# A change to a kernel

A Trainium2 kernel in Tile. Each change is traced through the code before it is run; then its result is given, and at the end why.

## The inputs

From the reference program:

~~~python
D_MODEL = 1024
BATCH = 1
SEQ = 512
DEPTH = 2
GRID_W = 64
CTX_LEN = 256
ROPE_THETA = 10000.0
NORM_EPS = 1e-6
NEG = -1e30
BRANCH_WIDTH = D_MODEL // 2
N_BRANCH = 3
A_HEAD = 64
A_HEADS = BRANCH_WIDTH // A_HEAD
A_DECAY_LORA = 64
A_ICLR_LORA = 64
A_GN_EPS = 64e-5
A_SHIFT_COLS = 3 * BRANCH_WIDTH + 2 * A_DECAY_LORA + 2 * A_ICLR_LORA
B_HEADS = 8
B_NOPE = 64
B_ROPE = 32
B_QK = B_NOPE + B_ROPE
B_V = BRANCH_WIDTH // B_HEADS
B_Q_LORA = 256
B_KV_LORA = 128
B_PROJ_COLS = B_Q_LORA + B_KV_LORA + B_ROPE
Q_BLOCK = 128
C_HEAD = 64
C_HEADS = BRANCH_WIDTH // C_HEAD
C_KV_HEADS = 2
C_GROUP = C_HEADS // C_KV_HEADS
C_KV_WIDTH = C_KV_HEADS * C_HEAD
C_PROJ_COLS = BRANCH_WIDTH + 2 * C_KV_WIDTH
WINDOW = 128
W_BLOCK = 128
N_IN = IN_CUTS[-1] + N_BRANCH * D_MODEL
kernel_name = "hybrid_rwkv7_mla_swa_diffusion_block"
_first_inputs = setup_inputs
_narrow_inputs = setup_inputs
~~~

The reference program's inputs, by name, type and shape:

~~~text
x: float32 [1, 512, 1024]
c: float32 [1, 1024]
ctx: float32 [1, 256, 1024]
c_ctx: float32 [1024]
ada_w: float32 [2, 1024, 3072]
ada_b: float32 [2, 3072]
norm_g: float32 [2, 1024]
w_in: float32 [2, 1024, 7584]
a_mu_prev: float32 [2, 1792]
a_mu_next: float32 [2, 1792]
a_w0: float32 [2, 2, 512]
a_w_up: float32 [2, 2, 64, 512]
a_a0: float32 [2, 2, 512]
a_a_up: float32 [2, 2, 64, 512]
a_k_k: float32 [2, 512]
a_k_a: float32 [2, 512]
a_r_k: float32 [2, 8, 64]
a_gn_g: float32 [2, 512]
a_gn_b: float32 [2, 512]
b_q_ln: float32 [2, 256]
b_kv_ln: float32 [2, 128]
b_w_uq: float32 [2, 256, 768]
b_w_ukv: float32 [2, 128, 1024]
b_qn_g: float32 [2, 96]
b_kn_g: float32 [2, 96]
c_qn_g: float32 [2, 64]
c_kn_g: float32 [2, 64]
c_sink: float32 [2, 8]
w_branch_out: float32 [2, 3, 512, 1024]
w_out: float32 [2, 1024, 1024]
~~~

## The kernel

This version passes the check below. Parts that the changes do not touch are left out, as marked.

~~~python
import math
from contextlib import ExitStack, contextmanager
from itertools import chain
import numpy as np
import concourse.bass as bass
import concourse.tile as tile
from concourse import mybir
F32 = mybir.dt.float32
F32R = mybir.dt.float32r
BF16 = mybir.dt.bfloat16
AF = mybir.ActivationFunctionType
ALU = mybir.AluOpType
# ... lines 13 to 16 left out
T, NC, NL = 768, 256, 512
CTX, LAT = (0, NC), (NC, NL)
# ... lines 19 to 28 left out
PC = {}
# ... lines 30 to 35 left out
FC = {"bq": (0, 96), "bk": (96, 96), "cq": (192, 64), "ck": (256, 64), "sink": (320, 8)}
# ... lines 37 to 44 left out
def build(tc, A, out, dbg=None):
# ... lines 46 to 48 left out
    es = ExitStack()
    cpool = es.enter_context(tc.tile_pool(name="const", bufs=1))
    wpool = es.enter_context(tc.tile_pool(name="wts", bufs=2))
    spool = es.enter_context(tc.tile_pool(name="stage", bufs=2))
    gps = es.enter_context(tc.tile_pool(name="gps", bufs=2, space=PSUM))
    rps = es.enter_context(tc.tile_pool(name="rps", bufs=2, space=PSUM))
    dpool = es.enter_context(tc.tile_pool(name="scr", bufs=1, space=DRAM))
    bands = {}
    @contextmanager
    def band(b):
        keep, mine = tc.cur_priority, bands.get(b, b * 1000000)
        tc.cur_priority = mine
        yield
        bands[b] = tc.cur_priority
        tc.cur_priority = keep
    def mark(label):
        if dbg is not None:
            dbg.append((label, nc.next_id()))
# ... lines 67 to 83 left out
    S.activation(sc2, c2, AF.Tanh, scale=0.5)
# ... lines 85 to 104 left out
    def split_w(src, shape, tag, bufs=2, pool=wpool, fbufs=4, eng=G):
        w32 = pool.tile(shape, F32, tag=tag + "f", name=tag + "f", bufs=fbufs)
        WD.dma_start(w32.rearrange("p a f -> p (a f)") if len(shape) > len(src.shape) else w32, src)
        wh = pool.tile(shape, F32R, tag=tag + "h", name=tag + "h", bufs=bufs)
# ... lines 109 to 113 left out
    def gemm(src, nk, xh, xl, segs, wide=False):
        ps = [(rps.tile([P, 512], F32, tag="c", name="gc", bufs=CB) if wide and n == 512 else
               gps.tile([P, 512], F32, tag="g", name="g", bufs=GB))[:, 0:n] for (s0, n) in segs]
        for k0 in range(0, nk, 4):
            with band(SERVE):
                wh, wl = split_w(src[:, k0:k0 + 4, :], [P, 4, P], "w")
            for (s0, n), p in zip(segs, ps):
                for k in range(k0, k0 + 4):
                    for a, (wt, xt) in enumerate(((wh, xh), (wh, xl), (wl, xh))):
# ... lines 123 to 125 left out
    def ada(l, pp, mod, parts, eng):
        o, w = PC["ada_b"]
        for q in parts:
            ps = gps.tile([4, 512], F32, tag="m", name="modps", bufs=1)
            for k in range(KT):
                with band(SERVE):
                    wh, wl = split_w(A["ada_w"][l, q, k], [P, 4, P], "w", eng=eng)
                for i, wt in enumerate((wh, wl)):
                    mm(ps, sc4[:, k, :], wt.rearrange("p a f -> p (a f)"), start=(k == 0 and i == 0),
                       stop=(k == KT - 1 and i == 1))
                yield
# ... lines 137 to 143 left out
    def params(l):
# ... lines 145 to 148 left out
        D = {n: pp[:, o:o + w] for n, (o, w) in PC.items()}
        der = cpool.tile([P, 14 + 8 + 8 + 4 + 4], F32, tag="der", name="der", bufs=2)
        c0 = der[:, 0:14]
        V.tensor_tensor(c0, D["mup"], D["mun"], ALU.add)
        V.tensor_scalar(c0, c0, -1.0, 1.0, ALU.mult, ALU.add)
        V.tensor_scalar(der[:, 14:22], D["w0"], 0.5, None, ALU.mult)
        V.tensor_scalar(der[:, 22:30], D["a0"], 0.5, None, ALU.mult)
        V.tensor_scalar(der[:, 30:34], D["ka"], 0.5, None, ALU.mult)
        V.tensor_scalar(der[:, 34:38], D["ka"], -0.5, 1.0, ALU.mult, ALU.add)
        D.update(c0=c0, w0h=der[:, 14:22], a0h=der[:, 22:30], ka1=der[:, 30:34], ka0=der[:, 34:38])
        F = {n: fp[:, o:o + w] for n, (o, w) in FC.items()}
        return pp, D, F
    def psum_bcast(cols, tag="r"):
        return rps.tile([P, cols], F32, tag=tag, name="pr", bufs=RB)
    def head(l, xs, D, mod, hh, hl):
        gs = cpool.tile([P, KT, 2], F32, tag="gs", name="gs", bufs=2)
        V.tensor_scalar(gs, mod[:, 8:16, :], 1.0, None, ALU.add)
        V.tensor_tensor(gs, gs, D["norm_g"].unsqueeze(2).to_broadcast([P, KT, 2]), ALU.mult)
        with tc.tile_pool(name="headp", bufs=2) as hp:
            acc = hp.tile([P, T], F32, name="acc", bufs=1)
            for k in range(KT):
                if k == 0:
                    S.activation(acc, xs[:, k, :], AF.Square)
                else:
                    sq = hp.tile([P, T], F32, tag="sq", name="sq")
                    S.activation(sq, xs[:, k, :], AF.Square)
                    V.tensor_tensor(acc, acc, sq, ALU.add)
            rs = hp.tile([P, T], F32, name="rs", bufs=1)
            for (s0, n) in (LAT, CTX):
                ps = psum_bcast(n)
                mm(ps, ones, acc[:, s0:s0 + n])
                S.activation(rs[:, s0:s0 + n], ps, AF.Ln, bias=b_eps, scale=1.0 / DM)
            S.activation(rs, rs, AF.Exp, scale=-0.5)
            for k in range(KT):
                t = hp.tile([P, T], F32, tag="ht", name="ht")
                for i, (s0, n) in enumerate((LAT, CTX)):
# ... lines 185 to 191 left out
    BOTH = (LAT, CTX)
    def nat(ap, d, s0, n, rows=ALL):
# ... lines 194 to 196 left out
    def nat3(ap, d, s0, n, rows=ALL):
        return nat(ap, d, s0, n, rows).rearrange("p (c t) -> p c t", t=64)
    def zphase(l, D, hh, hl, last, DL):
        W = A["w_in"][l]
        segs_r = (LAT,) if last else BOTH
        def shifted(j, dst, segs):
            c0, mp, mn = D["c0"][:, j:j + 1], D["mup"][:, j:j + 1], D["mun"][:, j:j + 1]
            for (s0, n), p in zip(segs, gemm(W[j], KT, hh, hl, segs, True)):
                S.activation(dst[:, s0:s0 + n], p, AF.Copy, scale=c0)
# ... lines 206 to 209 left out
        with tc.tile_pool(name="zp", bufs=1, reuse_waits="tile") as rp:
# ... lines 211 to 221 left out
            for p in range(4):
                def c1(n, j=p):
                    return D[n][:, j:j + 1]
# ... lines 225 to 232 left out
                S.activation(sq, kT, AF.Square, scale=c1("kk"))
# ... lines 234 to 238 left out
                S.activation(rs, rs, AF.Ln, scale=float(2.0 ** 20))
                S.activation(rs, rs, AF.Exp, bias=b_kk, scale=-0.5)
# ... lines 241 to 244 left out
                for d, src in enumerate((vT, vr)):
# ... lines 246 to 257 left out
                for d in range(2):
                    dr = slice(64 * d, 64 * d + 64)
                    th = tmp()
                    for (s0, n) in BOTH:
                        ps = psum_bcast(n)
                        mm(ps, wl_sb[dr, 0, :], twd[dr, s0:s0 + n])
                        S.activation(nat(th, d, s0, n), ps, AF.Tanh, bias=c1("w0h", 4 * d + p), scale=0.5)
# ... lines 265 to 270 left out
                    S.activation(Ep[:, :, 1:65], cum3, AF.Exp, scale=-DECAY)
                    V.tensor_copy(DL[:, :, 2 * p + d], Ep[:, :, 64])
                    Em = big("Em", [P, NCH, 64])
                    S.activation(Em, cum3, AF.Exp, scale=DECAY)
                    tha = tmp()
                    for (s0, n) in BOTH:
                        ps = psum_bcast(n)
                        mm(ps, wl_sb[dr, 1, :], adt[dr, s0:s0 + n])
                        S.activation(tha[:, s0:s0 + n], ps, AF.Tanh, bias=c1("a0h", 4 * d + p), scale=0.5)
# ... lines 280 to 309 left out
    def rwkv(l, D, last, DL, B):
        segs_r = (LAT,) if last else BOTH
        with tc.tile_pool(name="rw", bufs=1, reuse_waits="tile") as rp:
            yo = rp.tile([P, 4, T], F32, name="yo")
            st = {"seen": set(), "S": None}
            def prepare(g):
                t = {"TT": rp.tile([P, NS, 8, 64], F32, tag="TT", name="TT")}
                for h in range(2):
                    with band(B + 2):
                        t[h] = rwkv_scores(l, last, rp, g, h, t["TT"])
                    if h == 0:
                        yield
                with band(B + 2):
                    t["YB"] = rwkv_inverse(l, rp, g, t["TT"])
                yield t
            p = prepare(0)
            next(p)
            now = next(p)
            for g in range(NG):
                after = prepare(g + 1) if g + 1 < NG else iter([None, None])
                for s in range(NS):
                    with band(B + 1):
                        rwkv_step(l, last, g, s, yo, st, DL, rp, now[s // 2], now["YB"])
                    if s == NS // 2 - 1:
                        next(after)
                now = next(after)
            with band(B + 1):
                mark('rwO'+str(l))
                for p in range(4):
                    for (s0, n) in segs_r:
                        ro = rp.tile([P, 3, 512], F32, tag="BK", name="ro", bufs=2)
                        readout(l, D, ro, p, yo, s0, n)
    def readout(l, D, ro, p, yo, s0, n):
        def c1(n_):
            return D[n_][:, p:p + 1]
        bv, gt, sq = (ro[:, i, 0:n] for i in range(3))
# ... lines 346 to 354 left out
        S.activation(sq, ps, AF.Ln, bias=b_gn, scale=1.0 / 64)
        S.activation(sq, sq, AF.Exp, scale=-0.5)
# ... lines 357 to 360 left out
    def rwkv_scores(l, last, rp, g, h, TT):
        def big(name, shape, bufs=2):
            return rp.tile(shape, F32, tag=name, name=name, bufs=bufs)
        mark('rwD'+str(l))
# ... lines 365 to 383 left out
        mark('rwS'+str(l))
        TR = big("TR", [P, HS, 8, 2, 64])
        BKs = big("BKs", [P, HS, 2, 8, 64])
        for s in range(HS):
            has_r = i0 + s >= r0
            sT = HS * h + s
            for q in range(2):
                pds = slice(4 * q, 4 * q + 4)
                pss = [rps.tile([P, 4, P], F32, tag="r", name="scps", bufs=RB) for _ in range(2)]
                for j in range(4):
                    for par, rows in enumerate(halves):
# ... lines 395 to 399 left out
                for par, rows in enumerate(halves):
# ... lines 401 to 406 left out
            pss = [rps.tile([P, 8, 64], F32, tag="r", name="bkp", bufs=RB) for _ in range(2)]
            for pd in range(8):
                for par, rows in enumerate(halves):
# ... lines 410 to 413 left out
    def rwkv_inverse(l, rp, g, TT):
        mark('rwI'+str(l))
        half = [rp.tile([P, 2048], F32, tag="BK", name="inv", bufs=2) for _ in range(2)]
# ... lines 417 to 433 left out
        mark('rwL'+str(l))
# ... lines 435 to 454 left out
    def rwkv_step(l, last, g, s4, yo, st, DL, rp, parts, YB):
# ... lines 456 to 459 left out
        mark('rwC'+str(l))
        if True:
            i = g * NS + s4
            has_r = i >= r0
            if i == 0:
                for par, rows in enumerate(halves):
# ... lines 466 to 472 left out
            for pd in range(8):
                for par, rows in enumerate(halves):
# ... lines 475 to 484 left out
            if not last_step:
                Sp = rps.tile([P, 8, 64], F32, tag="c", name="Sp", bufs=CB)
                for pd in range(8):
                    for par, rows in enumerate(halves):
# ... lines 489 to 496 left out
            if has_r:
                Yp = rps.tile([P, 8, 64], F32, tag="r", name="Yp", bufs=RB)
                for pd in range(8):
                    if i > 0:
                        for par, rows in enumerate(halves):
                            mm(Yp[rows, pd, :], S0[rows, pd, :], AR[rows, 1, pd, s, :], start=(pd == 0),
                               stop=False, skip_group_check=True)
                for pd in range(8):
                    for par, rows in enumerate(halves):
# ... lines 506 to 515 left out
    def proj(l, hh, hl, j, dst, segs, kind):
        t = spool.tile([P, T], F32, tag="st", name="st", bufs=2)
        ps = gemm(A["w_in"][l][j], KT, hh, hl, segs)
        with band(SERVE):
            for (s0, n), p in zip(segs, ps):
                sl = slice(s0, s0 + n)
                if kind == "raw":
                    S.copy(t[:, sl], p)
                else:
                    S.activation(t[:, sl], p, AF.Tanh, scale=0.5)
                    if kind == "silu":
                        V.scalar_tensor_tensor(t[:, sl], t[:, sl], 1.0, p, ALU.add, ALU.mult)
            s0 = segs[-1][0]
            DMA.dma_start(dst[:, s0:T], t[:, s0:T])
    def gate_out(l, slot, y, segs):
        for (s0, n) in segs:
            g = spool.tile([P, 512], F32, tag="gt", name="gt", bufs=2)
# ... lines 533 to 538 stand in the diff
        q = w // 4
        t1 = ap.tile([P, nh * w], F32, tag="rp1", name="rp1", bufs=2)
        t2 = ap.tile([P, nh * w], F32, tag="rp2", name="rp2", bufs=2)
        a1 = t1[:, 0:nh * w].rearrange("p (h f) -> p h f", f=w)
        a2 = t2[:, 0:nh * w].rearrange("p (h a b i) -> p h a b i", h=nh, a=2, b=2)
        V.tensor_tensor(a1, x, cos.unsqueeze(1).to_broadcast([P, nh, w]), ALU.mult)
        x5 = x.rearrange("p h (a b i) -> p h a b i", a=2, b=2)
        s4 = sin.rearrange("p (a b i) -> p a b i", a=2, b=2)
        for b in range(2):
            V.tensor_tensor(a2[:, :, :, b, :], x5[:, :, :, 1 - b, :],
                            s4[:, :, b, :].unsqueeze(1).to_broadcast([P, nh, 2, q]), ALU.mult)
        V.tensor_tensor(x, a1, t2[:, 0:nh * w].rearrange("p (h f) -> p h f", f=w), ALU.add)
# ... lines 551 to 564 stand in the diff
            return gps.tile([P, 512], F32, tag="g", name="mps", bufs=GB)
        return rps.tile([P, 512], F32, tag="r", name="mps", bufs=RB)
    def row_max(ps, mx):
        V.tensor_reduce(mx, ps, AX.X, ALU.max)
    def max_rows(mx, r0, nt, row, out):
        rows = slice(r0, r0 + nt)
        ps = rps.tile([P, P], F32, tag="c", name="mxp", bufs=CB)
        mm(ps[rows], mx, ident)
        V.tensor_scalar(row[rows], ps[rows], -1.0, None, ALU.mult)
        V.tensor_tensor(out.rearrange("p (t q) -> p t q", q=P),
                        row[rows].bitcast(F32).unsqueeze(1).to_broadcast([nt, nt, P]),
                        ident[rows, rows].unsqueeze(2).to_broadcast([nt, nt, P]), ALU.mult)
    def probs(ap, st, n, scale, acc, first):
        hi = ap.tile([P, 512], F32R, tag="ph", name="ph", bufs=3)[:, 0:n]
        lo = ap.tile([P, 512], F32R, tag="pl", name="pl", bufs=3)[:, 0:n]
        e = acc if first else ap.tile([P, 512], F32, tag="pe", name="pe", bufs=3)[:, 0:n]
        S.activation(e, st, AF.Exp, scale=scale)
        S.copy(hi, e)
        V.tensor_tensor(lo, e, hi.bitcast(F32), ALU.subtract)
        if not first:
            G.tensor_tensor(acc, acc, e, ALU.add)
        return hi, lo
    def normalise(ap, yps, acc, n, y):
        h = n // 2
        tb = ap.tile([P, 256], F32, tag="tb", name="tb", bufs=2)[:, 0:h]
        lo, hi = slice(0, 64), slice(64, 128)
        S.copy(tb[lo], yps[hi, 0:h])
# ... lines 592 to 597 stand in the diff
        rec = ap.tile([P, 256], F32, tag="rec", name="rec", bufs=2)[:, 0:h]
        V.reciprocal(rec, sps)
        V.tensor_tensor(y[:, 0:h], tb[lo], rec[lo], ALU.mult)
        V.tensor_tensor(y[:, h:n], tb[hi], rec[hi], ALU.mult)
    def value_sums(n):
# ... lines 603 to 609 stand in the diff
        with tc.tile_pool(name="mla", bufs=1, reuse_waits="tile") as ap:
            qt = ap.tile([P, 6, 8, 96], F32, name="qt")
            kt = ap.tile([P, 6, 8, 96], F32, name="kt")
            vh = ap.tile([P, 6, 8, 2, 64], F32R, name="vh")
            with tc.tile_pool(name="mlap", bufs=1, reuse_waits="tile") as pp:
                krt = pp.tile([P, 6, 32], F32, name="krt")
                cqh = pp.tile([P, 3, T], F32R, name="cqh")
                cql = pp.tile([P, 3, T], F32R, name="cql")
                rawt = pp.tile([P, 3, T], F32, name="rawt")
                krr = pp.tile([32, T], F32, name="krr")
                DMA.dma_start(krr, zb_d[l][3][0:32, :])
                for j in (2, 0, 1):
# ... lines 622 to 627 left out
                for (j0, nj, g) in ((2, 1, "kvln"), (0, 2, "qln")):
                    segs = (LAT,) if (last and j0 == 0) else both
                    for (s0, n) in segs:
# ... lines 631 to 637 left out
                        S.activation(rs[:, 0:n], ps, AF.Ln, bias=b_eps, scale=1.0 / (nj * P))
                        S.activation(rs[:, 0:n], rs[:, 0:n], AF.Exp, scale=-0.5)
                        for j in range(nj):
                            V.scalar_tensor_tensor(rawt[:, j0 + j, sl], rawt[:, j0 + j, sl], D[g][:, j:j + 1],
                                                   rs[:, 0:n], ALU.mult, ALU.mult)
                            S.copy(cqh[:, j0 + j, sl], rawt[:, j0 + j, sl])
                            V.tensor_tensor(cql[:, j0 + j, sl], rawt[:, j0 + j, sl], cqh[:, j0 + j, sl].bitcast(F32),
                                            ALU.subtract)
                skr = pp.tile([P, 6], F32, name="skr")
                sq = pp.tile([P, 512], F32, tag="sqs", name="sqs", bufs=2)
                s3 = sq[:, 0:192].rearrange("p (t f) -> p t f", f=32)
                S.activation(s3, krt, AF.Square)
                V.tensor_reduce(skr, s3, AX.X, ALU.add)
# ... lines 651 to 657 stand in the diff
        hs = slice(4 * g, 4 * g + 4)
        ss = ap.tile([P, 2, 6, 4], F32, tag="ss", name="ss", bufs=2)
        for t in range(6):
            ts_ = slice(t * P, (t + 1) * P)
            if t >= tq0:
                ps = rps.tile([P, 384], F32, tag="r", name="qps", bufs=RB)
                n_ = 0
                for k in range(2):
                    for (a, w) in ((cqh, wqh), (cqh, wql), (cql, wqh)):
                        mm(ps, a[:, k, ts_], w[:, k * 384:(k + 1) * 384], start=(n_ == 0), stop=(n_ == 5))
                        n_ += 1
# ... lines 669 to 671 left out
                V.tensor_tensor(qt[:, t, hs], ps.rearrange("p (h f) -> p h f", f=96), bc_h(F["bq"], 4, 96), ALU.mult)
            ps = rps.tile([P, 512], F32, tag="c", name="kvps", bufs=CB)
            for n_, (a, w) in enumerate(((cqh, wkh), (cqh, wkl), (cql, wkh))):
                mm(ps, a[:, 2, ts_], w, start=(n_ == 0), stop=(n_ == 2))
# ... lines 676 to 679 left out
            V.tensor_tensor(kt[:, t, hs, 0:64], ps[:, 0:256].rearrange("p (h f) -> p h f", f=64),
                            bc_h(F["bk"][:, 0:64], 4, 64), ALU.mult)
            G.tensor_tensor(kt[:, t, hs, 64:96], krt[:, t:t + 1, :].to_broadcast([P, 4, 32]),
                            bc_h(F["bk"][:, 64:96], 4, 32), ALU.mult)
            v3 = ps[:, 256:512].rearrange("p (h f) -> p h f", f=64)
            S.copy(vh[:, t, hs, 0, :], v3)
            V.tensor_tensor(vh[:, t, hs, 1, :], v3, vh[:, t, hs, 0, :].bitcast(F32), ALU.subtract)
        if tq0:
            rsqrt_small(ap, ss[:, 0, tq0:6, :], 1.0 / 96)
            rsqrt_small(ap, ss[:, 1], 1.0 / 96)
        else:
            rsqrt_small(ap, ss, 1.0 / 96)
        cosb = C["cosb"].rearrange("p (t f) -> p t f", t=4)
        sinb = C["sinb"].rearrange("p (t f) -> p t f", t=4)
        for t in range(6):
            for i, x in enumerate((qt, kt)):
                if i == 0 and t < tq0:
                    continue
# ... lines 698 to 704 stand in the diff
        khs = [ap.tile([P, T], F32R, name=f"kh{i}") for i in range(2)]
# ... lines 706 to 712 stand in the diff
            ql = ap.tile([96, T], F32R, tag="ql", name="ql", bufs=2)
            for x, xh, xl, t0 in ((kt, kh, kl, 0), (qt, qh, ql, tq0)):
                for ta, tb in ((0, 2), (2, 6)):
                    if ta < t0:
                        continue
                    ps = rps.tile([96, (tb - ta) * P], F32, tag="c", name="trp", bufs=CB)
                    for t in range(ta, tb):
                        TE.transpose(ps[:, (t - ta) * P:(t - ta + 1) * P], x[:, t, hd, :], ident)
# ... lines 721 to 734 stand in the diff
            max_rows(mx[:, 0, tq0:6], 96, nt, row, qh[xr, tq0 * P:T])
            heads[hd] = kh, kl, qh, ql
        def attend(hd):
            kh, kl, qh, ql = heads[hd]
            par = hd % 2
            if par == 0:
                ys[hd // 2] = ap.tile([P, T], F32, tag="y", name="ymla", bufs=2)
            y = ys[hd // 2]
            acc = ap.tile([P, T], F32, tag="acc", name="acc", bufs=2)
            sums = {}
            def values(k, s0, n, hi, lo, nk):
                if k == 0:
                    sums[s0] = value_sums(n)
                for pt in (hi, lo):
# ... lines 749 to 755 stand in the diff
                now = []
                for (s0, n) in segs:
                    if k >= 2 and s0 == 0:
                        continue
                    sl = slice(s0, s0 + n)
                    st = rps.tile([P, 512], F32, tag="r", name="stp", bufs=RB)[:, 0:n]
                    mm(st, kh[0:xr.stop, ks], qh[0:xr.stop, sl], stop=False)
                    mm(st, kl[:, ks], qh[0:96, sl], start=False, stop=False)
                    mm(st, kh[0:96, ks], ql[:, sl], start=False)
                    now.append((k, s0, n) + probs(ap, st, n, scale, acc[:, sl], k == 0) + (6 if s0 else 2,))
                for a in late:
                    values(*a)
                late = now
                yield
# ... lines 770 to 778 stand in the diff
        with tc.tile_pool(name="gqa", bufs=1, reuse_waits="tile") as ap:
            KA = ap.tile([P, 2, T], F32R, name="KA")
            QA = ap.tile([P, 8, T], F32R, name="QA")
            KB = ap.tile([P, 2, 2, T], F32R, name="KB")
            QB = ap.tile([P, 8, T], F32R, name="QB")
            vh = ap.tile([P, 6, 2, 2, 64], F32R, name="vh")
            sink8 = ap.tile([P, 8], F32, name="sink8")
            V.tensor_scalar(sink8, F["sink"], 1.0 / scale, None, ALU.mult)
# ... lines 787 to 793 stand in the diff
        raw = ap.tile([P, 6, T], F32, name="raw")
        for j in (4, 5, 0, 1, 2, 3):
            s0 = NC if (last and j < 4) else 0
            DMA.dma_start(raw[:, j, s0:T], zb_d[l][4 + j][:, s0:T])
        qt = ap.tile([P, 6, 8, 64], F32, name="qt")
        kt = ap.tile([P, 6, 2, 64], F32, name="kt")
        ssq = ap.tile([P, 6, 8], F32, name="ssq")
        ssk = ap.tile([P, 6, 2], F32, name="ssk")
        for t in range(6):
            ts_ = slice(t * P, (t + 1) * P)
            if t >= tq0:
# ... lines 805 to 811 left out
                V.tensor_tensor(qt[:, t], p3, bc_h(F["cq"], 8, 64), ALU.mult)
# ... lines 813 to 820 left out
            V.tensor_tensor(kt[:, t], k3, bc_h(F["ck"], 2, 64), ALU.mult)
            S.copy(vh[:, t, :, 0, :], v3)
            V.tensor_tensor(vh[:, t, :, 1, :], v3, vh[:, t, :, 0, :].bitcast(F32), ALU.subtract)
        rsqrt_small(ap, ssq[:, tq0:6], 1.0 / 64)
# ... lines 825 to 827 left out
        for t in range(6):
            V.tensor_tensor(kt[:, t], kt[:, t], ssk[:, t, :].unsqueeze(2).to_broadcast([P, 2, 64]), ALU.mult)
            if t >= 2:
                rope(ap, t, kt[:, t], cosc[:, t - 2], sinc[:, t - 2], 2, 64)
            if t >= tq0:
                V.tensor_tensor(qt[:, t], qt[:, t], ssq[:, t, :].unsqueeze(2).to_broadcast([P, 8, 64]), ALU.mult)
                if t >= 2:
                    rope(ap, t, qt[:, t], cosc[:, t - 2], sinc[:, t - 2], 8, 64)
        for ta, tb in ((0, 2), (2, 6)):
            sl = slice(ta * P, tb * P)
            ps = rps.tile([P, (tb - ta) * P], F32, tag="r", name="ktp", bufs=RB)
            for t in range(ta, tb):
                TE.transpose(ps[:, (t - ta) * P:(t - ta + 1) * P], kt[:, t].rearrange("p h f -> p (h f)"), ident)
            for kv in range(2):
                src = ps[64 * kv:64 * kv + 64]
                S.copy(KA[0:64, kv, sl], src)
                for par, rows in enumerate((slice(64, 128), slice(0, 64))):
                    S.copy(KB[rows, par, kv, sl], src)
                own = slice(64 * kv, 64 * kv + 64)
                for par, rows in enumerate((slice(0, 64), slice(64, 128))):
                    V.tensor_tensor(KB[rows, par, kv, sl], src, KB[own, 1 - kv, kv, sl].bitcast(F32), ALU.subtract)
            if ta < tq0:
                continue
            for pr in range(4):
                ps = rps.tile([P, (tb - ta) * P], F32, tag="r", name="qtp", bufs=RB)
                for t in range(ta, tb):
                    TE.transpose(ps[:, (t - ta) * P:(t - ta + 1) * P],
                                 qt[:, t, 2 * pr:2 * pr + 2, :].rearrange("p h f -> p (h f)"), ident)
                for par in range(2):
                    own = slice(64 * par, 64 * par + 64)
                    oth = slice(64 - 64 * par, 128 - 64 * par)
                    S.copy(QB[own, 2 * pr + par, sl], ps[own])
# ... lines 860 to 870 stand in the diff
            for t in range(tq0, 6):
                keys = [k for k in (t - 1, t, t + 1) if 2 <= k < 6] if t >= 2 else []
                qs = slice(t * P, (t + 1) * P)
                for i, (k0, n) in enumerate([(0, 256)] + ([(keys[0] * P, len(keys) * P)] if keys else [])):
                    b = max_tile(last)[:, 0:n]
                    edges = [((k - keys[0]) * P, 1 if k < t else 2) for k in keys if k != t] if i else []
                    mm(b, QA[0:64, hd, qs], KA[0:64, kv, k0:k0 + n], stop=not edges, skip_group_check=bool(edges))
                    for e, (o_, w) in enumerate(edges):
# ... lines 879 to 885 stand in the diff
            row = ap.tile([P, P], F32R, tag="row", name="row", bufs=2)
            max_rows(mx[:, 0, tq0:6], 64, nt, row, QA[xr, hd, tq0 * P:T])
            er = ap.tile([P, P], F32, tag="er", name="er", bufs=2)
            S.activation(er[xr], row[xr].bitcast(F32), AF.Exp, bias=F["sink"][xr, hd:hd + 1], scale=scale)
            es = ap.tile([P, T], F32, tag="es", name="es", bufs=2)
            G.tensor_tensor(es[xr, tq0 * P:T].rearrange("p (t q) -> p t q", q=P),
                            er[xr].unsqueeze(1).to_broadcast([nt, nt, P]),
                            ident[xr, xr].unsqueeze(2).to_broadcast([nt, nt, P]), ALU.mult)
            sinks[hd] = es
        def attend(hd):
            kv, par = hd // 4, hd % 2
            if par == 0:
                ys[hd // 2] = ap.tile([P, T], F32, tag="y", name="ygqa", bufs=2)
            y = ys[hd // 2]
            acc = ap.tile([P, T], F32, tag="acc", name="acc", bufs=2)
            sums = {}
            def values(k, g0, s0, n, hi, lo, nk):
                if k == 0:
                    sums[g0] = value_sums(n)
                o = sums[g0][:, s0 - g0:s0 - g0 + n]
                for pt in (hi, lo):
                    mm(o, vh[:, k, kv].rearrange("p s f -> p (s f)"), pt, start=(k == 0 and pt is hi),
                       stop=(k == nk - 1 and pt is lo), skip_group_check=True)
# ... lines 909 to 915 stand in the diff
                now = []
                for (g0, n) in segs:
                    if k >= 2 and g0 == 0:
                        continue
                    s0, s1 = (g0, g0 + n) if k < 2 else (max(2, k - 1) * P, min(6, k + 2) * P)
                    n = s1 - s0
                    st = rps.tile([P, 512], F32, tag="r", name="stp", bufs=RB)[:, 0:n]
                    edges = [(t * P - s0, 1 if t < k else 2) for t in range(s0 // P, s1 // P) if t != k] if k >= 2 else []
                    mm(st, KA[0:xr.stop, kv, ks], QA[0:xr.stop, hd, s0:s1], stop=False, skip_group_check=bool(edges))
                    mm(st, KB[:, par, kv, ks], QB[:, hd, s0:s1], start=False, stop=not edges,
                       skip_group_check=bool(edges))
                    for e, (o_, w) in enumerate(edges):
                        mm(st[:, o_:o_ + P], win[:, 0], win[:, w], start=False, stop=(e == len(edges) - 1),
                           skip_group_check=True)
                    now.append((k, g0, s0, n) + probs(ap, st, n, scale, acc[:, s0:s1], k == 0) + (6 if g0 else 2,))
                for a in late:
                    values(*a)
                late = now
                yield
# ... lines 935 to 942 stand in the diff
        with band(SERVE):
            for j in range(4):
                for (s0, n) in segs:
                    sl = slice(s0, s0 + n)
                    yt = tp.tile([P, 512], F32, tag="ygt", name="ygt", bufs=2)
                    DMA.dma_start(yt[:, 0:n], yg_d[l][4 * n_ + j][:, sl])
# ... lines 949 to 954 stand in the diff
                    th = tp.tile([P, 512], F32, tag="zt", name="zt", bufs=3)[:, 0:n]
                    DMA.dma_start(th, th_zg[l][8 * n_ + j][:, s0:s0 + n])
                    V.scalar_tensor_tensor(th, th, 1.0, p_, ALU.add, ALU.mult)
                    put(j, s0, n, th)
    def early(l, n_, tp, segs):
        def put(j, s0, n, t):
            if n_:
                m0 = tp.tile([P, 512], F32, tag="m0", name="m0", bufs=2)[:, 0:n]
# ... lines 963 to 969 stand in the diff
            gh = tp.tile([P, 24, 2], F32, name="gh")
            V.tensor_scalar(gh, mod, 0.5, None, ALU.mult)
            mh = tp.tile([P, KT, T], F32R, name="mh")
            ml = tp.tile([P, KT, T], F32R, name="ml")
            def put(j, s0, n, t):
                sl = slice(s0, s0 + n)
                m0 = tp.tile([P, 512], F32, tag="m0", name="m0", bufs=3)[:, 0:n]
                DMA.dma_start(m0, m_d[l][j][:, sl])
# ... lines 978 to 984 stand in the diff
                for (s0, n), p_ in zip(segs, ps):
                    sl = slice(s0, s0 + n)
                    xo = tp.tile([P, 512], F32, tag="zt", name="xo", bufs=3)
                    DMA.dma_start(xo[:, 0:n], xsrc[:, j, sl])
                    i = 0 if s0 == LAT[0] else 1
                    dst = xs[:, j, sl] if not last else xo[:, 0:n]
                    V.scalar_tensor_tensor(dst, p_, gh[:, 16 + j, i:i + 1], xo[:, 0:n], ALU.mult, ALU.add)
                    if last:
                        DMA.dma_start(out[:, j, :], dst)
                    else:
                        DMA.dma_start(x_d[:, j, sl], dst)
    xctx = ExitStack()
    xp = xctx.enter_context(tc.tile_pool(name="xs", bufs=1, side="right"))
# ... lines 998 to 1001 left out
    mark('ada0')
    mods = [cpool.tile([P, 24, 2], F32, name=f"mod{l}") for l in range(2)]
    for _ in ada(0, pars[0][0], mods[0], range(4), V):
        pass
    side = chain(ada(0, pars[0][0], mods[0], range(4, 6), G), ada(1, pars[1][0], mods[1], range(6), G))
    for l in range(2):
        last = l == 1
        mod = mods[l]
        pp, D, F = pars[l]
        segs = (LAT,) if last else BOTH
        B = 10 * l
        hctx = ExitStack()
        hpool = hctx.enter_context(tc.tile_pool(name="h", bufs=1))
# ... lines 1015 to 1017 left out
        def fill(j, dst, sg, kind):
            proj(l, hh, hl, j, dst, sg, kind)
            for _ in zip(range(3), side):
                pass
        with band(B):
            mark(f'head{l}')
            head(l, xs, D, mod, hh, hl)
            xctx.close()
            mark(f'zph{l}')
            zphase(l, D, hh, hl, last, DL)
        with band(B + 4):
            for j in range(3):
                mark(f'zb{l}')
                fill(T_CQ + j, zb_d[l][j], (LAT,) if last and j < 2 else BOTH, "raw")
            mark(f'zb{l}')
            fill(T_KR, zb_d[l][3], BOTH, "raw")
            for j in range(4):
                mark(f'gA{l}')
                fill(T_GA + j, g_d[l][j], segs, "silu")
        rwkv(l, D, last, DL, B)
        with band(B + 4):
            for j in range(4):
                mark(f'gB{l}')
                fill(T_GB + j, g_d[l][4 + j], segs, "silu")
        with band(B + 4):
            for j in range(6):
                mark(f'zc{l}')
                fill(T_ZC + j, zb_d[l][4 + j], (LAT,) if last and j < 4 else BOTH, "raw")
            for j in range(4):
                mark(f'gC{l}')
                fill(T_GC + j, g_d[l][8 + j], segs, "silu")
        def gates():
            with band(B + 4):
# ... lines 1051 to 1071 stand in the diff
                xp = xctx.enter_context(tc.tile_pool(name="xs", bufs=1, side="right"))
                xs = xp.tile([P, KT, T], F32, name="xs")
            mark(f'tail{l}')
            tail(l, mod, last, xs)
    es.close()
def constants():
    f = np.float32
    cst = np.zeros((P, NCST), f)
    def put(n, a):
        o, w = CC[n]
        cst[:, o:o + w] = a
    i = np.arange(P)
    blk = (i[:, None] // 64 == i[None, :] // 64).astype(f)
    put("ident", np.eye(P, dtype=f))
    put("bones", blk)
    put("ones", 1.0)
    put("center", np.eye(P, dtype=f) - blk / f(64))
    j = np.arange(64)
    put("ms", ((i % 64)[:, None] < j[None, :]).astype(f))
    put("mi", ((i % 64)[:, None] <= j[None, :]).astype(f))
    put("sum4", (np.arange(2)[None, :] == i[:, None] % 2).astype(f))
# ... lines 1093 to 1095 left out
    for rot, c, s in ((32, "cosb", "sinb"), (64, "cosc", "sinc")):
# ... lines 1097 to 1102 left out
        for n, t in ((c, ct), (s, st)):
            put(n, t.reshape(4, P, rot).transpose(1, 0, 2).reshape(P, -1))
# ... lines 1105 to 1151 left out
~~~

## The check

Each version is built for the chip and then run in the instruction-level simulator with its race detector on. The run must end, and the outputs must be finite and agree with the reference within bounds. A version can fail by a data race, a semaphore race, a deadlock, NaN or inf, wrong values, a read of memory that it has not written, or a refusal by the build. The simulator fills memory that was never written with NaN and refuses most reads of bytes that still belong to an earlier tile. Tile gives a tile its slot at its first write; tiles of one tag take their slots in the order in which the code first writes them, while other ready work may be reordered; a deadlock over slots is found when the kernel is built.

## Change 1, to the kernel above

~~~diff
--- before.py
+++ after.py
@@ -533,6 +533,9 @@
             DMA.dma_start(g[:, 0:n], g_d[l][slot][:, s0:s0 + n])
             V.scalar_tensor_tensor(g[:, 0:n], g[:, 0:n], 0.5, y[:, s0:s0 + n], ALU.mult, ALU.mult)
             DMA.dma_start(yg_d[l][slot][:, s0:s0 + n], g[:, 0:n])
+    def gated(*a):
+        gate_out(*a)
+        yield
     def bc_h(ap, nh, w):
         return ap.unsqueeze(1).to_broadcast([P, nh, w])
     def rope(ap, tt, x, cos, sin, nh, w):
@@ -551,14 +554,24 @@
     def rsqrt_small(ap, x, scale):
         S.activation(x, x, AF.Ln, bias=b_eps, scale=scale)
         S.activation(x, x, AF.Exp, scale=-0.5)
-    def turns(n, prepare, attend):
+    def turns(n, prepare, attend, later, filler):
         for _ in prepare(0):
             pass
         for hd in range(n):
             ahead = prepare(hd + 1) if hd + 1 < n else iter(())
-            for _ in attend(hd):
+            for i, _ in enumerate(attend(hd)):
                 next(ahead, None)
+                if i == 1:
+                    for x in later:
+                        for _ in x:
+                            pass
+                    later.clear()
+                if i == 3:
+                    next(filler, None)
             for _ in ahead:
+                pass
+        for x in later:
+            for _ in x:
                 pass
     def max_tile(last):
         if last:
@@ -592,6 +605,7 @@
         S.copy(tb[hi], yps[lo, h:n])
         V.tensor_tensor(tb[lo], tb[lo], yps[lo, 0:h], ALU.add)
         V.tensor_tensor(tb[hi], tb[hi], yps[hi, h:n], ALU.add)
+        yield
         sps = rps.tile([P, 256], F32, tag="c", name="sps", bufs=CB)[:, 0:h]
         mm(sps[lo], ones[:, 0:64], acc[:, 0:h])
         mm(sps[hi], ones[:, 0:64], acc[:, h:n])
@@ -603,7 +617,7 @@
         if n == 512:
             return gps.tile([P, 512], F32, tag="m", name="yps", bufs=1)
         return rps.tile([P, 512], F32, tag="c", name="ypc", bufs=CB)[:, 0:n]
-    def mla(l, D, F, last):
+    def mla(l, D, F, last, filler):
         both = (LAT, CTX)
         scale = 96 ** -0.5
         tq0 = 2 if last else 0
@@ -651,7 +665,7 @@
                 for g in range(2):
                     mla_project(l, F, pp, g, cqh, cql, krt, skr, qt, kt, vh, tq0)
             with tc.tile_pool(name="mlah", bufs=1, reuse_waits="tile") as hp:
-                mla_heads(l, last, hp, qt, kt, vh, scale, tq0)
+                mla_heads(l, last, hp, qt, kt, vh, scale, tq0, filler)
     def mla_project(l, F, ap, g, cqh, cql, krt, skr, qt, kt, vh, tq0):
         wqh, wql = split_w(A["w_uq"][l, g].rearrange("p k f -> p (k f)"), [P, 768], "wu", 1, ap, 1)
         wkh, wkl = split_w(A["w_ukv"][l, g], [P, 512], "wk", 1, ap, 1)
@@ -698,7 +712,7 @@
                 V.tensor_tensor(x[:, t, hs], x[:, t, hs], ss[:, i, t, :].unsqueeze(2).to_broadcast([P, 4, 96]), ALU.mult)
                 if t >= 2:
                     rope(ap, t, x[:, t, hs, 64:96], cosb[:, t - 2], sinb[:, t - 2], 4, 32)
-    def mla_heads(l, last, ap, qt, kt, vh, scale, tq0):
+    def mla_heads(l, last, ap, qt, kt, vh, scale, tq0, filler):
         nt = 6 - tq0
         xr = slice(96, 96 + nt)
         segs = (LAT,) if last else (LAT, CTX)
@@ -706,7 +720,7 @@
         qhs = [ap.tile([P, T], F32R, name=f"qh{i}") for i in range(2)]
         for kh in khs:
             S.copy(kh[xr, :], ones[xr, 0:1].to_broadcast([nt, T]))
-        heads, ys = {}, {}
+        heads, ys, later = {}, {}, []
         def prepare(hd):
             kh, qh = khs[hd % 2], qhs[hd % 2]
             kl = ap.tile([96, T], F32R, tag="kl", name="kl", bufs=2)
@@ -721,14 +735,14 @@
                     sl = slice(ta * P, tb * P)
                     S.copy(xh[0:96, sl], ps)
                     V.tensor_tensor(xl[:, sl], ps, xh[0:96, sl].bitcast(F32), ALU.subtract)
-                yield
+            yield
             mx = ap.tile([P, 2, 6], F32, tag="mx", name="mx", bufs=2)
             for t in range(tq0, 6):
                 for i, (k0, n) in enumerate(((0, 384), (384, 384)) if t >= 2 else ((0, 256),)):
                     b = max_tile(last)[:, 0:n]
                     mm(b, qh[0:96, t * P:(t + 1) * P], kh[0:96, k0:k0 + n])
                     row_max(b, mx[:, i, t:t + 1])
-                if t != 0:
+                if t in (3, 5):
                     yield
             V.tensor_tensor(mx[:, 0, 2:6], mx[:, 0, 2:6], mx[:, 1, 2:6], ALU.max)
             row = ap.tile([P, P], F32R, tag="row", name="row", bufs=2)
@@ -749,7 +763,8 @@
                     mm(sums[s0], vh[:, k, hd].rearrange("p s f -> p (s f)"), pt, start=(k == 0 and pt is hi),
                        stop=(k == nk - 1 and pt is lo))
                 if k == nk - 1:
-                    normalise(ap, sums[s0], acc[:, s0:s0 + n], n, y[64 * par:64 * par + 64, s0:s0 + n])
+                    later.append(normalise(ap, sums[s0], acc[:, s0:s0 + n], n, y[64 * par:64 * par + 64, s0:s0 + n]))
+                    next(later[-1])
             late = []
             for k in range(6):
                 ks = slice(k * P, (k + 1) * P)
@@ -770,9 +785,9 @@
             for a in late:
                 values(*a)
             if par:
-                gate_out(l, 4 + hd // 2, y, segs)
-        turns(8, prepare, attend)
-    def gqa(l, D, F, last):
+                later.append(gated(l, 4 + hd // 2, y, segs))
+        turns(8, prepare, attend, later, filler)
+    def gqa(l, D, F, last, filler):
         both = (LAT, CTX)
         scale = 64 ** -0.5
         tq0 = 2 if last else 0
@@ -787,7 +802,7 @@
             with tc.tile_pool(name="gqap", bufs=1, reuse_waits="tile") as pp:
                 gqa_prepare(l, F, last, pp, KA, KB, QA, QB, vh, tq0)
             with tc.tile_pool(name="gqah", bufs=1, reuse_waits="tile") as hp:
-                gqa_heads(l, F, last, hp, KA, KB, QA, QB, vh, sink8, scale, tq0)
+                gqa_heads(l, F, last, hp, KA, KB, QA, QB, vh, sink8, scale, tq0, filler)
     def gqa_prepare(l, F, last, ap, KA, KB, QA, QB, vh, tq0):
         for kv in range(2):
             S.copy(KA[64:64 + 6 - tq0, kv], ones[64:64 + 6 - tq0, 0:1].to_broadcast([6 - tq0, T]))
@@ -860,11 +875,11 @@
                     S.copy(QA[0:64, 2 * pr + par, sl], ps[own])
                     V.tensor_tensor(QB[oth, 2 * pr + par, sl], ps[own], QB[own, 2 * pr + par, sl].bitcast(F32),
                                     ALU.subtract)
-    def gqa_heads(l, F, last, ap, KA, KB, QA, QB, vh, sink8, scale, tq0):
+    def gqa_heads(l, F, last, ap, KA, KB, QA, QB, vh, sink8, scale, tq0, filler):
         nt = 6 - tq0
         xr = slice(64, 64 + nt)
         segs = (LAT,) if last else (LAT, CTX)
-        ys, sinks = {}, {}
+        ys, sinks, later = {}, {}, []
         def prepare(hd):
             kv = hd // 4
             mx = ap.tile([P, 2, 6], F32, tag="mx", name="mx", bufs=2)
@@ -879,7 +894,7 @@
                         mm(b[:, o_:o_ + P], win[:, 0], win[:, w], start=False, stop=(e == len(edges) - 1),
                            skip_group_check=True)
                     row_max(b, mx[:, i, t:t + 1])
-                if t != 0:
+                if t in (3, 5):
                     yield
             V.tensor_tensor(mx[:, 0, 2:6], mx[:, 0, 2:6], mx[:, 1, 2:6], ALU.max)
             V.tensor_scalar(mx[:, 0, tq0:6], mx[:, 0, tq0:6], sink8[:, hd:hd + 1], None, ALU.max)
@@ -909,7 +924,8 @@
                 if k == nk - 1:
                     g1 = NC if g0 == 0 else T
                     G.tensor_tensor(acc[xr, g0:g1], acc[xr, g0:g1], sinks[hd][xr, g0:g1], ALU.add)
-                    normalise(ap, sums[g0], acc[:, g0:g1], g1 - g0, y[64 * par:64 * par + 64, g0:g1])
+                    later.append(normalise(ap, sums[g0], acc[:, g0:g1], g1 - g0, y[64 * par:64 * par + 64, g0:g1]))
+                    next(later[-1])
             late = []
             for k in range(6):
                 ks = slice(k * P, (k + 1) * P)
@@ -935,8 +951,8 @@
             for a in late:
                 values(*a)
             if par:
-                gate_out(l, 8 + hd // 2, y, segs)
-        turns(8, prepare, attend)
+                later.append(gated(l, 8 + hd // 2, y, segs))
+        turns(8, prepare, attend, later, filler)
     def branch(l, n_, tp, segs, wide, put):
         yh = tp.tile([P, 4, T], F32R, tag="yh", name="yh", bufs=1)
         yl = tp.tile([P, 4, T], F32R, tag="yl", name="yl", bufs=1)
@@ -949,6 +965,7 @@
                     S.copy(yh[:, j, sl], yt[:, 0:n])
                     G.tensor_tensor(yl[:, j, sl], yt[:, 0:n], yh[:, j, sl].bitcast(F32), ALU.subtract)
         for j in range(8):
+            yield
             ps = gemm(A["w_bo"][l, n_, j], 4, yh, yl, segs, wide)
             with band(SERVE):
                 for (s0, n), p_ in zip(segs, ps):
@@ -963,7 +980,7 @@
                 DMA.dma_start(m0, m_d[l][j][:, s0:s0 + n])
                 G.tensor_tensor(t, t, m0, ALU.add)
             DMA.dma_start(m_d[l][j][:, s0:s0 + n], t)
-        branch(l, n_, tp, segs, False, put)
+        return branch(l, n_, tp, segs, False, put)
     def tail(l, mod, last, xs):
         segs = (LAT,) if last else (LAT, CTX)
         with tc.tile_pool(name="tailp", bufs=1, reuse_waits="tile") as tp:
@@ -978,7 +995,8 @@
                 V.tensor_tensor(t, t, m0, ALU.add)
                 S.copy(mh[:, j, sl], t)
                 V.tensor_tensor(ml[:, j, sl], t, mh[:, j, sl].bitcast(F32), ALU.subtract)
-            branch(l, 2, tp, segs, True, put)
+            for _ in branch(l, 2, tp, segs, True, put):
+                pass
             xsrc = A["xT"] if l == 0 else x_d
             for j in range(8):
                 ps = gemm(A["w_out"][l, j], 8, mh, ml, segs, True)
@@ -1051,21 +1069,42 @@
                 for j in range(24):
                     mark(f'zg{l}')
                     fill(T_ZG + j, th_zg[l][j], segs, "tanh")
+        bctx = ExitStack()
+        def later(n_):
+            g = early(l, n_, bp, segs)
+            with band(B + 4):
+                next(g)
+            for _ in range(8):
+                yield
+                with band(B + 4):
+                    mark(f'bo{l}')
+                    next(g, None)
+        def merge_pool():
+            hctx.close()
+            return bctx.enter_context(tc.tile_pool(name="bo", bufs=1, reuse_waits="tile"))
+        fillers = [iter(()), iter(())]
         if last:
             gates()
+            bp = merge_pool()
+            fillers = [later(0), later(1)]
         with band(B + 3):
             mark(f'mla{l}')
-            mla(l, D, F, last)
+            mla(l, D, F, last, fillers[0])
             mark(f'gqa{l}')
-            gqa(l, D, F, last)
+            if last:
+                for _ in range(9):
+                    next(fillers[1], None)
+            gqa(l, D, F, last, fillers[1])
         if not last:
             gates()
-        hctx.close()
-        with band(B + 4):
-            with tc.tile_pool(name="bo", bufs=1, reuse_waits="tile") as bp:
-                for n_ in range(2):
-                    mark(f'bo{l}')
-                    early(l, n_, bp, segs)
+            bp = merge_pool()
+            for n_ in range(2):
+                for _ in later(n_):
+                    pass
+        else:
+            for _ in chain(*fillers):
+                pass
+        bctx.close()
         with band(B + 5):
             if not last:
                 xctx = ExitStack()
~~~

### Trace

1. Hunks in order.
- `gated` wraps `gate_out` as a generator (tag "gt", `yg_d`).
- `turns` gains `later` and `filler`: at i == 1 it drains `later`, at i == 3 it takes one `next(filler)`, and it drains `later` once more after all heads.
- `normalise` yields after its reads of `yps`; the later half uses a PSUM "c" tile `sps`, plus `rec` and `y`.
- `mla`, `mla_heads`, `gqa` and `gqa_heads` pass `filler`. `prepare` yields less often.
- `values` appends the normaliser to `later` and advances it once; the gate is appended too.
- `branch` yields before each j; `early` returns that generator; `tail` exhausts it.
- The main loop gets a `later(n_)` generator, `merge_pool` and `fillers`. In the last layer pool "bo" (tags yh, yl with bufs=1, plus ygt, zt, m0) is open while mla and gqa run.

2. `prepare` in mla. The yield moves out of the loop over (kt, qt), so there is one, then two more at t = 3 and t = 5. That makes three yields and four resumptions; attend yields six times (k = 0..5, `yield` at the end of each k), so `ahead` ends inside the loop. Any rest is drained by `for _ in ahead`. `heads[hd+1]` is set before `attend(hd+1)`. This closes. In gqa there are two yields, and `sinks[hd]` is likewise set in time.

3. Is a deferred normaliser's data overwritten? Non-last layer, head 0: values(k=1) for CTX runs in iteration k = 2, before yield i = 2, so the CTX normaliser starts then. The LAT one starts after the loop. Both `tb` slots (bufs=2) are held. Head 1 drains `later` at i = 1, and its own CTX normaliser takes `tb` at i = 2. Two are live at most, so `tb` closes. `acc` (bufs=2): head 0's is last read at head 1, i = 1; head 2's third acc comes after that in the code. `y` (bufs=2): pair 0's gate is drained in head 2 at i = 1, while pair 1's tile holds the second slot; pair 2 starts in head 4. This closes as well.

4. The PSUM "m" tile, bufs=1: LAT `sums` of head hd is read only in the first half of `normalise`, and `next(later[-1])` runs that half at once. The next head's `value_sums(512)` follows in the code, so no cycle arises. `sps` on "c" at i = 1 falls while the CTX `ypc` of the same head is open (from values(k=0) in iteration k = 1 to k = 2). That needs a second "c" slot; CB's line is left out, so its number is not guessed.

5. Order inside `later`: the list holds the LAT normaliser of the odd head, then `gated`. The list is drained in order, so y is complete before `gate_out` reads it. After head 7, the trailing loop `for x in later` drains the last pair. So yg_d[l][4..7] are all traced before mla returns, and branch 1 may read them.

6. Trip count of `later(n_)`. Call 1: `g = early(...)`, `next(g)` runs the load of yh/yl up to branch's `yield` at j = 0, then the `yield` at the top of trip 0. Call 2: `next(g)` emits j = 0. Call 9: `next(g)` emits j = 7 and ends. So nine calls are needed for a branch.

7. How many does mla give `fillers[0]` in the last layer? `if i == 3: next(filler, None)` fires once per head, and `turns(8, ...)` has eight heads, so 8 calls. Call 1 is the load, calls 2 to 8 emit j = 0..6. Branch 0's j = 7 is not emitted when mla returns.

8. What completes it? After mla the code says `for _ in range(9): next(fillers[1], None)`. The index is 1, not 0. By step 6 these nine calls run branch 1 entirely: load, then j = 0..7. gqa then gets an exhausted `fillers[1]`, and its eight nexts do nothing. `fillers[0]` is resumed only in `for _ in chain(*fillers)`, after gqa. So branch 0's j = 7 is traced after all of branch 1.

9. First consequence, values: branch 1's `put(7, ...)` executes `DMA.dma_start(m0, m_d[l][j][:, s0:s0 + n])` with j = 7 before anything has written m_d[1][7] in the LAT columns (assuming the per-layer tensor that the index names). Afterwards branch 0's put(7) overwrites that row, losing branch 1. Left alone, this gives an unwritten read and then wrong data.

10. Second consequence, slots: both branches take `yh = tp.tile(..., tag="yh", bufs=1)` from the same `bp`. Branch 1's first write of yh needs the single slot, which is freed only after every accessor of branch 0's yh. One accessor is the j = 7 gemm, `(wh, xh), (wh, xl), (wl, xh)` with xh = old yh. Can that gemm be moved ahead of branch 1? It needs:
- a "g" PSUM tile from `gps`, since `wide` is False;
- "wf"/"wh" tiles from split_w, shared by all gemms, bufs 4 and 2.

Tiles of one tag are first written in code order, and branch 1's eight "g" and "w" tiles stand earlier in the code. Branch 1's j = 0 matmul is the first write of its "g" tile, and it reads the new yh. So: new yh waits for old yh's release; that waits for branch 0 j = 7; that waits for its "g" tile's turn behind branch 1 j = 0; and that waits for new yh. The cycle closes. Priorities do not open it, since it runs through slots and tag order. With "wh" at bufs=2 it closes a second time: branch 1 j = 0 and j = 1 hold both slots and j = 2 waits.

11. Layer 0 for comparison: `for _ in later(n_)` exhausts n_ = 0 before n_ = 1, in order. There the rotation of yh is plain. `gates()` runs before `merge_pool()` closes the h pool, so hh/hl are not read afterwards. `tail` exhausts its generator.

12. Remaining places: bctx is opened after hctx closes and closed after mla and gqa pools have closed, so nesting is LIFO. The deferred copies keep `tb[lo]` with `yps[lo]` on the same partitions, as before. The size of the "bo" pool beside "mla" cannot be totalled from the printed lines.

13. Weighing: the slot cycle of step 10 holds on every schedule and is met while the kernel is built, before the simulator could see the unwritten m_d row or the wrong sum of step 9. The CB count and the SBUF total remain open but do not carry the verdict. The forecast is a deadlock over slots, yh against the "g"/"w" tags, with the misdirected nine-call drain as its root.

Verdict before the run: it deadlocks (chance of passing: 4 in 100).

### Result

The version deadlocked.

~~~text
DeadlockException: Deadlock detected!
Tile yh_21579 (needed by I-21583, InstTensorCopy from kernel.py::965) is waiting for a slot of tag 'yh' (without tag= or offset=, a tile's tag is its name) of pool 'bo' (bufs=1); all of that tag's slots are held by yh_20397.
Tile m0_21671 (needed by I-21672, InstDMACopy from kernel.py::980) is waiting for a slot of tag 'm0' (without tag= or offset=, a tile's tag is its name) of pool 'bo' (bufs=2); all of that tag's slots are held by m0_21619, m0_21645.
Tile ygt_21589 (needed by I-21590, InstDMACopy from kernel.py::964) is waiting for a slot of tag 'ygt' (without tag= or offset=, a tile's tag is its name) of pool 'bo' (bufs=2); all of that tag's slots are held by ygt_21581, ygt_21585.
Tile wh_21652 (needed by I-21654, InstTensorCopy from kernel.py::110) is waiting for a slot of tag 'wh' (without tag= or offset=, a tile's tag is its name) of pool 'wts' (bufs=2); all of that tag's slots are held by wh_21600, wh_21626.
Tile wf_21754 (needed by I-21755, InstDMACopy from kernel.py::107) is waiting for a slot of tag 'wf' (without tag= or offset=, a tile's tag is its name) of pool 'wts' (bufs=4); all of that tag's slots are held by wf_21650, wf_21676, wf_21702, wf_21728.
Tile zt_21694 (needed by I-21695, InstDMACopy from kernel.py::973) is waiting for a slot of tag 'zt' (without tag= or offset=, a tile's tag is its name) of pool 'bo' (bufs=3); all of that tag's slots are held by zt_21616, zt_21642, zt_21668.
Tile gt_22964 (needed by I-22965, InstDMACopy from kernel.py::533) is waiting for a slot of tag 'gt' (without tag= or offset=, a tile's tag is its name) of pool 'stage' (bufs=2); all of that tag's slots are held by gt_22422, gt_22693.
If the tiles on a line above must be live at the same time, raise bufs= for their tag or give some of them another tag.
  line 1186, in kernel: with tile.TileContext(nc) as tc:
~~~

## Trying a fix

Steps 8 and 10 found it: `yh_21579` waits for `yh_20397` in pool `bo` (bufs=1), while `wh_21600` and `wh_21626` hold both `wh` slots. The drain must finish `fillers[0]` after mla, so its index is the fault; a second `yh` slot would leave `m_d` misordered.

~~~diff
--- before.py
+++ after.py
@@ -1094,5 +1094,5 @@
             if last:
                 for _ in range(9):
-                    next(fillers[1], None)
+                    next(fillers[0], None)
             gqa(l, D, F, last, fillers[1])
         if not last:
~~~

Mla's eight calls load branch 0 and emit j = 0..6; the drain emits j = 7. Branch 1 then starts in gqa, after the last reader of the old `yh`, and `chain` emits its j = 7. The `m_d` writes thus precede their reads. Branch 1's gemms now share "g" and "w" with gqa's work, in code order without a visible cycle. The unprinted CB and the space total remain small risks. Chance of passing: 90 in 100.

The patched version passed the check.

The run confirms that the order of the two branches was the whole obstacle; the patched version was not run on a chip. The patch cures the fault: the drain's first call emits branch 0's j = 7, its other eight find the generator exhausted, and branch 1 is spread over gqa, except for its j = 7, which `chain` emits. No part of the change is given up. One sentence before the run is too wide: in the printed lines gqa takes "g" tiles, through `max_tile`, but none from `split_w`, so of those two tags only "g" is shared.

## Why change 1 failed

A slot is free again only after every accessor of its tile, while tiles of one tag are first written in the order of the code, as the check states. So the last reader of a single-slot tile must not itself wait, through the order of another tag, behind a user of the next tile. Here branch 0's j = 7 gemm takes its "wh" tile behind those of branch 1, whose gemms read the new `yh`. Before the change `early` was a plain call that ran a whole branch, and the loop over `n_` kept the two in order.

On a chip. The build stops while the instructions are being ordered, so no program exists and nothing reaches a chip.

The trace in hindsight. The forecast was right. Steps 6 to 8 decided it, and step 10 turned their count into the slot cycle. One sentence of step 12 is false, without effect on the verdict: the copies in `normalise` stand before its `yield`, so they are not deferred, and `S.copy(tb[lo], yps[hi, 0:h])` crosses the partition halves. Only the adds pair `tb[lo]` with `yps[lo]`. Step 3 also gives pair 1's `y` its slot too early, again without effect: its first write stands after the `yield` of `normalise` and is drained in head 3, so in head 2 at i = 1 it holds none yet. Step 10's "wh" form shows in the message; its "g" form is not printed there and rests on the order rule alone.

The patched version settles step 4's doubt over the left-out CB and step 12's over the space of "bo", since it keeps both. Step 9's early read of m_d row 7 was never run. The patched version does not have it, because branch 0's `put(7, ...)` now precedes branch 1's.

To carry over. When straight-line work becomes a generator resumed by another loop, count the resumptions it needs against those supplied, and check that what is left over neither waits behind users of the next tile for a slot that it still reads, nor comes after the readers of what it writes.
